# A change to a kernel

A Trainium2 kernel in raw Bass. Each change is traced through the code before it is run; then its result is given, and at the end why.

## The inputs

From the reference program:

~~~python
D_MODEL = 1024
BATCH = 1
SEQ = 256
DEPTH = 2
CHUNK = 64
N_META = 16
D_MIX = D_MODEL
D_POOL = D_MIX // 4
D_CONV = D_MIX // 4
D_RET = D_MIX - D_POOL - D_CONV
POOL_WINDOWS = (2, 4, 8, 16)
N_POOL_GROUPS = len(POOL_WINDOWS)
POOL_GROUP = D_POOL // N_POOL_GROUPS
CONV_WIDTH = 31
RET_HEADS = 4
RET_HEAD_DIM = D_RET // RET_HEADS
ROPE_BASE = 10000.0
D_FF = ((8 * D_MODEL // 3 + 63) // 64) * 64
D_IN = D_POOL + 2 * D_CONV + 4 * D_RET
DEEPNORM_ALPHA = (2.0 * DEPTH) ** 0.25
DEEPNORM_BETA = (8.0 * DEPTH) ** -0.25
LN_EPS = 1e-5
HEAD_DIM = 64
Q_BLOCK = 128
EPS = 1e-6
NEG_INF = -1e30
A_HEADS = 8
A_PATTERNS = ((128, 1), (512, 4), (2048, 16))
B_HEADS = 4
B_DK = 64
B_DV = 128
B_GATE_RANK = 16
B_GATE_TAU = 16.0
B_CHUNK = 64
C_HEADS = 8
C_KV_HEADS = 2
C_WINDOW = 128
D_HEADS = 8
D_Q_RANK = 384
D_KV_RANK = 256
D_NOPE = 64
D_ROPE = 32
D_V = 64
D_FF_2 = -(-8 * D_MODEL // (3 * 256)) * 256
L0_IN = sum(L0_IN_SIZES)
L0_MIX = A_HEADS * HEAD_DIM + B_HEADS * B_DV
def setup_inputs(seed=0):
    out = dict(first_inputs(seed))
    for name, value in second_inputs(seed + 1).items():
        if name != "x":
            out[name + "_2"] = value
    return out
def setup_inputs(seed=0):
    import zlib
    import numpy as np
    out = dict(_drawn_inputs(seed))
    spreads = {}
    factors = {'conv_db': 3.476,
     'conv_ln_b': 6.91,
     'norm_ffn_post_2': 3.329,
     'gla_norm_2': 3.473,
     'mla_q_norm_2': 8.0,
     'mla_kv_norm_2': 7.509}
    for name, (base, spread) in spreads.items():
        noise = np.random.default_rng([zlib.crc32(name.encode()), seed]).standard_normal(out[name].shape)
        drawn = base * np.exp(spread * noise) if base else spread * noise
        out[name] = __import__('jax').numpy.asarray(drawn.astype(out[name].dtype))
    for name, factor in factors.items():
        out[name] = (out[name] * factor).astype(out[name].dtype)
    return out
~~~

## The kernel

This version passes the check below. Parts that the changes do not touch are left out, as marked.

~~~python
from contextlib import ExitStack
import numpy as np
import concourse.bass as bass
from concourse import mybir
F32 = mybir.dt.float32
F32R = mybir.dt.float32r
I32 = mybir.dt.int32
ALU = mybir.AluOpType
ACT = mybir.ActivationFunctionType
AX = mybir.AxisListType
P = 128
D = 1024
KD = D // P
META = 16
SEQ = 256
T = META + SEQ
LAYERS = 2
FT = 22
# ... lines 19 to 21 left out
HEADS = 4
# ... lines 23 to 25 left out
UP_BLOCKS = 2 * KD
# ... lines 27 to 37 left out
BRANCH_FFN, BRANCH_MIX = 0.5 / ALPHA, 1.0 / ALPHA
# ... lines 39 to 41 left out
V_LN, V_PSC, V_CDB, V_CG, V_CB, V_GN, V_DW = 0, 48, 50, 52, 54, 56, 60
NV = V_DW + 2 * TAPS
U_ING, U_INB, U_RMS, U_GATEB, U_GLAN, U_QN, U_KVN = 0, 8, 16, 80, 82, 83, 86
# ... lines 45 to 52 left out
    def next(self, sem, by=1):
        self.skip(sem, by)
        return self.at(sem, 0)
# ... lines 56 to 59 left out
    def value(self, ahead, pairs=0, plus=0):
        return pairs * 2 + (self.c + ahead + plus)
# ... lines 62 to 65 left out
    def wslot(self, ahead):
        return (self.c + ahead + self.flip) % 2
def region(*spans):
    spans = [list(s) for s in spans]
    def take(size):
        size = -(-size // 32) * 32
        for s in spans:
            if s[1] - s[0] >= size:
                s[0] += size
                return s[0] - size
        raise AssertionError((size, spans))
    take.spans = spans
    return take
def pairs_of(eng, n, step, done=2):
# ... lines 80 to 86 left out
def forward(nc, a):
    with ExitStack() as ctx:
# ... lines 89 to 91 left out
        S = SEQ
# ... lines 93 to 111 left out
        g_hi = place("g_hi", [P, FT, T], F32R)
        glo_at = cursor[0]
        g_lo = place("g_lo", [P, FT, T], F32R)
        g_end = cursor[0]
        ones = place("ones", [P, P])
        ident = place("ident", [P, P])
        vec = place("vec", [P, LAYERS, NV])
        uvec = place("uvec", [P, NU])
        sinks = place("sinks", [P, 8])
# ... lines 121 to 146 left out
        one = placer(region((ghi_at + KD * T4, glo_at), (glo_at + KD * T4, g_end), (late_end, limit)))
# ... lines 148 to 172 left out
        table = placer(region((decay_at, rest_at)))
        rel_a = table("rel_a", [P, 2, S])
        logc = table("logc", [P, 2, S])
        rel_c = table("rel_c", [P, 2, S])
        mask_d = table("mask_d", [P, 2, S])
        tril = table("tril", [P, P])
        scan_m = table("scan_m", [P, S])
# ... lines 180 to 185 stand in the diff
        inv_s = table("inv_s", [P, S])
        q2 = table("q2", [P, 2, S])
        tok_s = table("tok_s", [P, 2])
# ... lines 189 to 191 left out
        both = placer(both_at)
        att_s = both("att_s", [P, 2, 2, S + 1])
        att_p = both("att_p", [P, 2, 2, S + 1])
        att_pT = both("att_pT", [P, 2, 4, P])
# ... lines 196 to 199 left out
        odd = placer(region(*both_at.spans))
# ... lines 201 to 220 left out
        qc = odd("qc", [P, 4, S])
        kdup = odd("kdup", [P, 2, S])
        vc = odd("vc", [P, 2, P])
        qd = odd("qd", [P, 8, S])
# ... lines 225 to 230 stand in the diff
            return ctx.enter_context(nc.semaphore(name))
        loaded = [sem(f"raw_loaded{i}") for i in range(2)]
        w_hi_done = sem("w_hi_done")
        w_ready = sem("w_ready")
# ... lines 235 to 237 left out
        chunk_used = sem("chunk_used")
# ... lines 239 to 244 left out
        tables_loaded = sem("tables_loaded")
# ... lines 246 to 311 left out
        mix_ready = sem("mix_ready")
# ... lines 313 to 318 left out
        rt_in = sem("rt_in")
        rt_ready = sem("rt_ready")
# ... lines 321 to 326 stand in the diff
        at_exp = sem("at_exp")
# ... lines 328 to 332 left out
        at_done = sem("at_done")
# ... lines 334 to 351 left out
        c_std = sem("c_std")
# ... lines 353 to 355 left out
        qd_ready = sem("qd_ready")
        qd_copied = sem("qd_copied")
        qd_roped = sem("qd_roped")
        kn_ready = sem("kn_ready")
        kn_copied = sem("kn_copied")
        vd_ready = sem("vd_ready")
        vd_copied = sem("vd_copied")
        kd_ready = sem("kd_ready")
# ... lines 364 to 367 left out
        act_seq = sem("act_seq")
# ... lines 369 to 375 left out
        def half(buf, hd, lo, n):
            return buf[64 * (hd % 2):64 * (hd % 2) + 64, hd // 2, lo:lo + n]
        def both_tiles(row, lo=0):
            return row[:, lo:T].rearrange("p (a n) -> p a n", a=1).broadcast_to([P, 2, T - lo])
        def xk(k):
            return h[:, k, META:T]
        class First:
# ... lines 383 to 388 stand in the diff
            v = u - 1 if u <= start else u - 2
            return v if v >= 0 and unit_banks(v, start)[0] is unit_banks(u, start)[0] else None
# ... lines 391 to 395 left out
        def _(sp):
# ... lines 397 to 400 left out
            sp.dma_start(x_tok[0:META, 2, :], a["x"][2 * P - META:SEQ, :]).then_inc(x_loaded[2], 16)
            sp.dma_start(ident[:], a["ident"]).then_inc(ident_loaded, 16)
            def load(src, blocks, ahead, pairs=0):
                slot = st.slot(ahead)
                sp.wait_ge(w_ready, st.value(ahead, pairs, 1))
                sp.dma_start(raw[:, slot, 0:blocks * P], src).then_inc(loaded[slot], 16)
# ... lines 407 to 443 left out
        def _(pool):
# ... lines 445 to 479 left out
            for l in range(LAYERS):
# ... lines 481 to 489 left out
                residual_sums(2)
# ... lines 491 to 497 stand in the diff
                for u in units:
                    t, b = UNITS[u % UN][0], u % 2
                    pool.wait_ge(at_inv, u + 1)
                    for e in range(2):
                        last = pool.tensor_scalar(att_p[:, b, e, 1:1 + P * (t + 1)],
# ... lines 503 to 514 stand in the diff
        @block.tensor
        def _(pe):
            seen, st, first = Seen(), Stream(), First()
            def mm3(out, w, x, first, last):
                pe.matmul(out, w[0], x[0], start=first, stop=False)
                pe.matmul(out, w[0], x[1], start=False, stop=False)
                return pe.matmul(out, w[1], x[0], start=False, stop=last)
            def wpair(slot, b, n=1):
                return w_hi[:, slot, b * P:(b + n) * P], w_lo[:, slot, b * P:(b + n) * P]
# ... lines 524 to 527 left out
            def chunk_is_split(ahead, pairs=0):
                return st.value(ahead, pairs, 3)
# ... lines 530 to 641 left out
            def ffn(n=T, shifted=0, prelude=False):
                def up(i, j, c=None):
# ... lines 644 to 666 left out
                    last.then_inc(chunk_used, 1)
# ... lines 668 to 672 left out
                    up(i, 1)
# ... lines 674 to 684 stand in the diff
                    lasts[0].then_inc(tile_ready, 1)
                    lasts[1].then_inc(chunk_used, 1)
            def project_out(n=T):
                for c in range(1, OUT_CHUNKS):
                    pe.wait_ge(w_ready, chunk_is_split(c))
                    for e in range(2):
# ... lines 691 to 699 left out
                        last.then_inc(chunk_used if e else tile_ready, 1)
# ... lines 701 to 799 left out
                def scores(hd):
                    for t, (lo, m) in enumerate(KTOK):
                        n = 3 * hd + t
                        if n >= 4:
                            pe.wait_ge(ret_p, seen.at(ret_p, n - 3))
                        pe.matmul(ps[n % 4][0:m, 0:T], kT[:, hd, lo:lo + m], qT[:, hd, :],
                                  start=True, stop=True).then_inc(ret_s, 1)
# ... lines 807 to 855 left out
            def attention(u, units, start, base, q, k, v, ready, v_ready):
# ... lines 857 to 866 left out
                if 0 <= u - 3 < units:
# ... lines 868 to 872 left out
                    if before is not None:
                        pe.wait_ge(at_done, base + before + 1)
# ... lines 875 to 880 left out
                if 0 <= u - 2 < units:
# ... lines 882 to 885 left out
                    if before is not None:
                        pe.wait_ge(at_tc, base + before + 1)
                    for e in range(2):
                        for kt in range(t + 1):
# ... lines 890 to 896 stand in the diff
                          lambda u, hd, t: half(ka, hd, 0, P * (t + 1)),
                          lambda u, hd, kt: va[:, kt, hd * 64:hd * 64 + 64],
                          lambda u: pe.wait_ge(z2_copied, 4 * (u // 2) + 2),
                          lambda u: pe.wait_ge(z2_copied, 4 if u < 4 else 12))
            def between(c):
                if c == 4:
                    pe.wait_ge(z2_copied, 7)
# ... lines 904 to 910 left out
            pe.wait_ge(at_done, UN)
# ... lines 912 to 933 left out
            for hd in range(5):
# ... lines 935 to 946 left out
                if hd:
                    pe.wait_ge(gla_sqd, hd)
                    pe.matmul(ps[hd - 1][:, 0:S], ones[:], g_sq[:, hd - 1, :], start=True, stop=True)\
                        .then_inc(gla_var, 1)
            pe.wait_ge(gla_done, 2)
# ... lines 952 to 982 stand in the diff
                        pe.wait_ge(c_sqd, g + 1)
                        if g:
                            pe.wait_ge(z2_copied, 25 + 6)
                        for k in range(n):
# ... lines 987 to 1002 stand in the diff
                                last = mm3(bank[:, t * 2 * P:(t + 1) * 2 * P], hpair(k, t * P, P),
                                           wpair(slot, 2 * k, 2), k == 0, k == KD - 1)
# ... lines 1005 to 1007 left out
                    last.then_inc(chunk_used if e else tile_ready, 1)
# ... lines 1009 to 1012 left out
            pe.wait_ge(z2_copied, 25 + 10)
            def latent(k, lo, n):
                return g_hi[:, k, lo:lo + n], g_lo[:, k, lo:lo + n]
            pe.wait_ge(w_ready, chunk_is_split(0))
            pe.wait_ge(c_ready, 5)
            for j in range(4):
                if j >= 2:
                    pe.wait_ge(kn_copied, j - 1)
# ... lines 1021 to 1053 stand in the diff
                pe.wait_ge(x_ready, k + 1)
                for t in range(2):
                    last = pe.transpose(ps[k][:, t * P:(t + 1) * P], h[:, k, META + t * P:META + (t + 1) * P],
                                        ident[:])
                last.then_inc(out_t, 1)
        @block.scalar
        def _(act):
            seen, st, first = Seen(), Stream(), First()
            def split_next(blocks, pairs=0, ahead=1, spare=False, part=None):
                if blocks:
                    slot, into = st.slot(ahead), w_hi[:, st.wslot(ahead)]
                    if spare:
                        into = wx_hi
                    act.wait_ge(loaded[slot], st.loads(ahead, pairs))
                    if part is not None:
                        act.wait_ge(chunk_used, st.value(ahead, pairs, -1))
                    elif not spare:
                        act.wait_ge(chunk_used, st.value(ahead, pairs))
                    lo = part * blocks // 2 * P if part else 0
                    hi = blocks // 2 * P if part == 0 else blocks * P
                    last = act.activation(into[:, lo:hi], raw[:, slot, lo:hi], ACT.Copy)
                    if part != 0:
                        last.then_inc(w_hi_done, 1)
# ... lines 1077 to 1266 left out
            def mix_split(k, n):
                act.activation(g_hi[:, k, first.lo:n], y[:, k, first.lo:n], ACT.Copy,
                               scale=BRANCH_MIX if n == T else 1.0)\
                    .then_inc(mix_hi, 1)
# ... lines 1271 to 1481 left out
            act.activation(k_tok[:].rearrange("p t j n -> p (t j n)"), ps[7][:, :], ACT.Copy).then_inc(gla_ktc, 1)
            act.wait_ge(at_done, UN)
# ... lines 1484 to 1486 left out
            for hd in range(6):
# ... lines 1488 to 1490 left out
                if 1 <= hd < 5:
                    act.wait_ge(gla_var, hd)
                    act.activation(g_std[:, hd - 1, :], ps[hd - 1][:, 0:S], ACT.Sqrt, scale=1.0 / P,
                                   bias=eps[:, 1:2]).then_inc(gla_std, 1)
                if hd >= 2:
                    act.wait_ge(gla_done, hd - 1)
                    mix_split(4 + hd - 2, S)
            project_out(S)
# ... lines 1499 to 1508 stand in the diff
            for k in range(5):
                last = act.activation(y[:, k, 0:S], cqkv[:, k, :], ACT.Square)
# ... lines 1511 to 1517 stand in the diff
                    last = act.activation(kdup[64 * e:64 * e + 64, kv, :], q2[64 * kv:64 * kv + 64, 1, :], ACT.Copy)
            last.then_inc(kdup_ready, 1)
            split_next(2 * KD, 0, 5)
            for g, width in enumerate((384, 256)):
                act.wait_ge(c_var, g + 1)
# ... lines 1523 to 1529 stand in the diff
                                      scale=tok_s[:, t:t + 1])
            last.then_inc(vc_ready, 1)
            for k in range(5):
# ... lines 1533 to 1585 stand in the diff
            post_norm()
            for k in range(KD):
                act.wait_ge(out_t, k + 1)
                act.activation(x_tok[:, 0:2, k * P:(k + 1) * P],
                               ps[k][:, 0:2 * P].rearrange("p (t n) -> p t n", t=2), ACT.Copy).then_inc(out_c, 1)
        @block.vector
        def _(dve):
            seen, st, first = Seen(), Stream(), First()
            def link(ins):
                ins.then_inc(dve_seq, 1)
                dve.wait_ge(dve_seq, seen.next(dve_seq))
            def split_next(blocks, pairs=0, ahead=1, spare=False):
                if blocks:
                    slot, n = st.slot(ahead), blocks * P
                    hi, lo = (wx_hi, wx_lo) if spare else (w_hi[:, st.wslot(ahead)], w_lo[:, st.wslot(ahead)])
                    dve.wait_ge(w_hi_done, st.value(ahead, pairs, 1))
                    dve.tensor_tensor(lo[:, 0:n], raw[:, slot, 0:n], hi[:, 0:n].bitcast(F32), ALU.subtract)\
                        .then_inc(w_ready, 1)
# ... lines 1604 to 1795 left out
                def take(c):
                    deferred_norm(c, q_ffn[:, c % 2], 2 * (c % 2), ps[2 * c:2 * c + 2], True)
# ... lines 1798 to 1900 left out
            def mix_split(tiles, n):
                lo = first.lo
                for k in tiles:
                    dve.wait_ge(mix_hi, seen.next(mix_hi))
                    dve.scalar_tensor_tensor(g_lo[:, k, lo:n], y[:, k, lo:n], BRANCH_MIX if n == T else 1.0,
                                             g_hi[:, k, lo:n].bitcast(F32), ALU.mult, ALU.subtract)\
                        .then_inc(mix_ready, 1)
# ... lines 1908 to 1936 left out
            for l in range(LAYERS):
# ... lines 1938 to 1953 left out
                def conv_tap(i):
# ... lines 1955 to 1960 left out
                    else:
                        ins = dve.scalar_tensor_tensor(out, u, w, out, ALU.mult, ALU.add)
# ... lines 1963 to 1973 left out
                def take(c):
                    z = 2 * c
                    if c == 2:
                        dve.wait_ge(z_copied, seen.at(z_copied, 2))
                    deferred_norm(c, q_in[:, c % 2], 2 * c, ps[z:z + 2], False)
# ... lines 1979 to 2066 left out
            def logits(u, low, add_bias):
                t, j = UNITS[u % UN]
                b, keys = u % 2, P * (t + 1)
                dve.wait_ge(at_s, u + 1)
                if u >= 2:
                    dve.wait_ge(at_exp, u - 1)
                if low == 0:
                    dve.tensor_copy(att_s[:, b, :, 0], sinks[:, 2 * j:2 * j + 2])
                start = UN if u < UN else 2 * UN
                link(add_bias(unit_banks(u, start), b, t, j, keys))
                dve.tensor_reduce(att_max[:, b, :], att_s[:, b, :, low:1 + keys], AX.X, ALU.max, negate=True)\
                    .then_inc(at_max, 1)
            def inverse(u):
                dve.wait_ge(at_exp, u + 1)
                dve.reciprocal(att_inv[:, u % 2, :], att_sum[:, u % 2, :]).then_inc(at_inv, 1)
            def sloped(rel):
                def add(banks, b, t, j, keys):
                    for e in range(2):
                        last = dve.scalar_tensor_tensor(att_s[:, b, e, 1:1 + keys], rel[:, t, 0:keys],
                                                        2.0 ** -(2 * j + e + 1), banks[e][:, 0:keys],
                                                        ALU.mult, ALU.add)
                    return last
                return add
# ... lines 2090 to 2095 left out
            def causal(banks, b, t, j, keys):
# ... lines 2097 to 2100 left out
            def in_stream(sizes, after, before, then):
                for c in range(len(sizes)):
                    before(c)
                    if c:
# ... lines 2105 to 2111 stand in the diff
                if 2 <= c < UN + 2:
                    logits(c - 2, 1, dilated)
                if 3 <= c < UN + 3:
# ... lines 2115 to 2167 left out
            for i in range(6):
# ... lines 2169 to 2177 left out
                if i >= 2:
                    mix_split((i + 2,), S)
            project_out(S)
            seen.skip(var_ready, 1)
# ... lines 2182 to 2192 stand in the diff
                    dve.wait_ge(chunk_used, st.value(c, 0, 2))
# ... lines 2194 to 2212 stand in the diff
            link(dve.reciprocal(gf[:, :, 0:S], sig[:, :, 0:S]))
            take(4, 0, qc[:, 0, :], scale=dev_s).then_inc(z2_copied, 1)
            for k in range(5):
                g, col = (0, U_QN + k) if k < 3 else (1, U_KVN + k - 3)
                dve.scalar_tensor_tensor(cqkv[:, k, :], cqkv[:, k, :], uvec[:, col:col + 1],
                                         gf[:, g, 0:S], ALU.mult, ALU.mult).then_inc(c_nrm, 1)
            take(4, 1, qc[:, 1, :], scale=dev_s).then_inc(z2_copied, 1)
            for k in range(5):
                dve.wait_ge(c_hi, k + 1)
# ... lines 2222 to 2254 stand in the diff
            post_norm(U_RMS + 56)
def tables():
# ... lines 2257 to 2263 left out
    seen = chunk[:, None] <= chunk[None, :]
# ... lines 2265 to 2270 left out
    ang = (np.arange(T, dtype=np.float32)[:, None] * inv[None, :]).T.astype(f8)
# ... lines 2272 to 2283 left out
    t["rel_c"] = by_tile(np.where((rel >= 0) & (rel <= 127), -rel, -1e30))
    t["mask_d"] = by_tile(np.where(rel >= 0, 0.0, -1e30))
    i = np.arange(P)
    t["tril"] = (i[:, None] <= i[None, :]) & (i[:, None] // 64 == i[None, :] // 64)
    t["scan_m"] = np.tile(np.arange(SEQ) % 64 != 0, (P, 1))
    half = 16
# ... lines 2290 to 2298 stand in the diff
    return w.reshape(k // P, P, n // cols, cols).transpose(2, 1, 0, 3)
# ... lines 2300 to 2318 left out
    return np.stack([g, u], axis=3).reshape(FT, P, UP_BLOCKS * P)
# ... lines 2320 to 2323 left out
def lay_out(i):
# ... lines 2325 to 2339 left out
    a["even_w"] = in_chunks(padded(i["ab_w_in_2"][0], D, 25 * P), EVEN_GROUPS, EVEN_ORDER)
# ... lines 2341 to 2347 stand in the diff
    w = i["mla_w_uq_2"][0].reshape(384, 8, 96)
    w = np.concatenate([w, w[:, :, 80:96], w[:, :, 64:80]], axis=2).reshape(384, 8 * P)
# ... lines 2350 to 2370 left out
        for col, name, n in ((V_PSC, "pool_scale", 2), (V_CDB, "conv_db", 2), (V_CG, "conv_ln_g", 2),
                             (V_CB, "conv_ln_b", 2), (V_GN, "ret_gn_g", 4)):
# ... lines 2373 to 2387 left out
    a["sinks"] = np.tile(i["swa_sinks_2"][0], (P, 1))
# ... lines 2389 to 2405 left out
~~~

## The check

Each version is built for the chip and then run in the instruction-level simulator with its race detector on. The run must end, and the outputs must be finite and agree with the reference within bounds. A version can fail by a data race, a semaphore race, a deadlock, NaN or inf, wrong values, a read of memory that it has not written, or a refusal by the build. The simulator fills memory that was never written with NaN and refuses most reads of bytes that still belong to an earlier tile.

## Change 1, to the kernel above

~~~diff
--- before.py
+++ after.py
@@ -180,6 +180,7 @@
         gup = table("gup", [P, 2, P])
         rcos = table("rcos", [P, S])
         rsin = table("rsin", [P, S])
+        rope_q = table("rope_q", [P, S])
         dev = table("dev", [P, S])
         var_e = table("var_e", [P, S])
         dev_s = table("dev_s", [P, S])
@@ -225,6 +226,13 @@
         kd = odd("kd", [P, 8, S])
         vd = odd("vd", [P, 2, 512])
         rt = odd("rt", [P, 2, S])
+        o_tok = odd("o_tok", [P, 2, 512])
+        o_max = odd("o_max", [P, 4, 8])
+        o_sum = odd("o_sum", [P, 4, 8])
+        o_inv = odd("o_inv", [P, 4, 8])
+        o_sink = odd("o_sink", [P, 2, 8])
+        n_sinks = odd("n_sinks", [P, 8])
+        c_max = odd("c_max", [P, 8, 2])
         cqkv = place("cqkv", [P, 5, S], offset=sq_at)
         ps = [ctx.enter_context(nc.psum_tensor(f"bank{i}", [P, 512], F32)) for i in range(8)]
         def sem(name):
@@ -321,6 +329,18 @@
         kq_ready = sem("kq_ready")
         kdup_ready = sem("kdup_ready")
         vc_ready = sem("vc_ready")
+        od_s = sem("od_s")
+        od_max = sem("od_max")
+        od_exp = sem("od_exp")
+        od_t = sem("od_t")
+        od_tc = sem("od_tc")
+        od_o = sem("od_o")
+        od_norm = sem("od_norm")
+        od_tt = sem("od_tt")
+        od_hi = sem("od_hi")
+        od_lo = sem("od_lo")
+        sink_in = sem("sink_in")
+        sink_exp = sem("sink_exp")
         z2_copied = sem("z2_copied")
         at_s = sem("at_s")
         at_max = sem("at_max")
@@ -383,6 +403,8 @@
             lo = 0
         UNITS = [(t, j) for j in range(4) for t in range(2)]
         UN = len(UNITS)
+        ODD_UNITS = [(p, t, slice(h, h + 3 - p, 2 - p)) for p in range(2) for t in range(2)
+                     for h in ((0, 2, 4, 6) if p else (0, 1, 4, 5))]
         def unit_banks(u, start):
             return ps[0:4] if u >= start and u % 2 else ps[4:8]
         def same_banks(u, start):
@@ -491,7 +513,7 @@
                 if l == LAYERS - 1:
                     for dst, name in ((rel_a, "rel_a"), (logc, "logc"), (rel_c, "rel_c"), (mask_d, "mask_d"),
                                       (tril, "tril"), (scan_m, "scan_m"), (gup, "gup"), (rcos, "rcos"),
-                                      (rsin, "rsin")):
+                                      (rsin, "rsin"), (rope_q, "rope_q")):
                         pool.dma_start(dst[:], a[name]).then_inc(tables_loaded, 16)
                 residual_sums(1)
             def divide(units):
@@ -503,12 +525,12 @@
                                                   att_p[:, b, e, 1:1 + P * (t + 1)],
                                                   att_inv[:, b, e:e + 1], None, ALU.mult)
                     last.then_inc(at_norm, 1)
-            for units in (range(UN), range(UN, 3 * UN)):
-                if units[0]:
+            for layer in range(2):
+                if layer:
                     add_tiles(squared, sq, S, KD)
                 else:
                     seen.skip(squared, KD)
-                divide(units)
+                    divide(range(UN))
                 add_tiles(squared, sq, S)
                 add_tiles(squared, sq, S, KD)
                 add_tiles(squared, sq, S)
@@ -674,11 +696,12 @@
                 st.c += FT
                 seen.skip(up_free, FT)
                 ffn_down(n)
-            def project_first(tiles, n=T):
+            def project_first(tiles, n=T, ready=mix_ready):
                 if 0 in tiles:
                     pe.wait_ge(w_ready, chunk_is_split(0))
                 for k in tiles:
-                    pe.wait_ge(mix_ready, seen.next(mix_ready))
+                    if ready is not None:
+                        pe.wait_ge(ready, seen.next(ready))
                     lasts = [mm3(ps[4 + e][:, first.lo:n], wpair(st.wslot(0), e * KD + k), gpair(k, n),
                                  k == 0, k == KD - 1) for e in range(2)]
                 if KD - 1 in tiles:
@@ -890,7 +913,7 @@
                             last = pe.transpose(unit_banks(u, start)[2][:, (2 * e + kt) * P:(2 * e + kt + 1) * P],
                                                 att_p[:, u % 2, e, 1 + kt * P:1 + (kt + 1) * P], ident[:])
                     last.then_inc(at_t, 1)
-            pe.wait_ge(tables_loaded, 16 * 9)
+            pe.wait_ge(tables_loaded, 16 * 10)
             squares_sum(S)
             def step_a(u):
                 attention(u, UN, UN, 0, lambda u, hd, t: half(qa, hd, t * P, P),
@@ -952,31 +975,75 @@
             project_first(range(KD), S)
             project_out(S)
             ffn_s()
-            def step_cd(u):
-                def ready(u):
-                    if u < UN:
-                        pe.wait_ge(z2_copied, 25 + 6 + u // 2 + 1)
-                        pe.wait_ge(kdup_ready, 1)
-                        if u == 0:
-                            pe.wait_ge(c_std, 2)
+            def scores(u):
+                p, t, heads = ODD_UNITS[u]
+                if p == 0:
+                    pe.wait_ge(z2_copied, 25 + 6 + (heads.start + 2) // 2 + 1)
+                    pe.wait_ge(kdup_ready, 1)
+                    if u == 0:
+                        pe.wait_ge(c_std, 2)
+                else:
+                    pe.wait_ge(qd_roped, heads.start + 2)
+                    pe.wait_ge(kd_ready, 1)
+                    pe.wait_ge(kn_copied, 4)
+                if u >= 2:
+                    pe.wait_ge(od_max if u < 10 else od_exp, u - 1)
+                for e, hd in enumerate(range(8)[heads]):
+                    out = ps[4 + u % 2][:, e * S:e * S + P * (t + 1)]
+                    if p == 0:
+                        last = pe.matmul(out, half(qc, hd, t * P, P),
+                                         kdup[64 * (hd % 2):64 * (hd % 2) + 64, hd // 4, 0:P * (t + 1)], start=True, stop=True)
                     else:
-                        pe.wait_ge(qd_roped, 2 * (u % UN // 2) + 2)
-                        pe.wait_ge(kd_ready, 1)
-                attention(u, 2 * UN, UN, UN,
-                          lambda u, hd, t: half(qc, hd, t * P, P) if u < UN else qd[0:96, hd, t * P:(t + 1) * P],
-                          lambda u, hd, t: kdup[64 * (hd % 2):64 * (hd % 2) + 64, hd // 4, 0:P * (t + 1)]
-                          if u < UN else kd[0:96, hd, 0:P * (t + 1)],
-                          lambda u, hd, kt: vc[:, kt, (hd // 4) * 64:(hd // 4) * 64 + 64]
-                          if u < UN else vd[:, kt, hd * 64:hd * 64 + 64], ready,
-                          lambda u: pe.wait_ge(vc_ready, 1))
+                        pe.matmul(out, qd[:, hd, t * P:(t + 1) * P], kd[:, hd, 0:P * (t + 1)],
+                                  start=True, stop=False)
+                        last = pe.matmul(ps[4 + u % 2][:, e * S + t * P:e * S + (t + 1) * P], ident[:],
+                                         mask_d[:, t, t * P:(t + 1) * P], start=False, stop=True)
+                last.then_inc(od_s, 1)
+            def transposes(u):
+                t = ODD_UNITS[u][1]
+                pe.wait_ge(od_exp, u + 1)
+                if u >= 2:
+                    pe.wait_ge(od_tc, u - 1)
+                for e in range(2):
+                    for kt in range(t + 1):
+                        o = (e * (t + 1) + kt) * P
+                        last = pe.transpose(ps[6 + u % 2][:, o:o + P], att_p[:, u % 2, e, kt * P:(kt + 1) * P], ident[:])
+                last.then_inc(od_t, 1)
+            def weighted(u):
+                p, t, heads = ODD_UNITS[u]
+                pe.wait_ge(od_tc, u + 1)
+                if p == 0:
+                    pe.wait_ge(vc_ready, 1)
+                    pe.wait_ge(z2_copied, 25 + 8)
+                else:
+                    pe.wait_ge(vd_copied, 2)
+                    pe.wait_ge(od_lo, t + 1)
+                for e, hd in enumerate(range(8)[heads]):
+                    for kt in range(t + 1):
+                        v = vd[:, kt, hd * 64:hd * 64 + 64] if p else vc[:, kt, (hd // 4) * 64:(hd // 4) * 64 + 64]
+                        last = pe.matmul(ps[2 + t][:, hd * 64:hd * 64 + 64], att_pT[:, u % 2, e * (t + 1) + kt, :], v,
+                                         start=kt == 0, stop=kt == t)
+                last.then_inc(od_o, 1)
+            def by_feature(p, t):
+                pe.wait_ge(od_norm, 2 * p + t + 1)
+                for k in range(4):
+                    last = pe.transpose(ps[2 + t][:, k * P:(k + 1) * P], o_tok[:, t, k * P:(k + 1) * P], ident[:])
+                last.then_inc(od_tt, 1)
+            def step(u):
+                if u < 16:
+                    scores(u)
+                if 0 <= u - 2 < 16:
+                    transposes(u - 2)
+                if 0 <= u - 3 < 16:
+                    weighted(u - 3)
             def between(c):
                 if c == 2:
                     pe.wait_ge(sum_in, seen.next(sum_in))
                 elif c == 3:
                     pe.wait_ge(inv_ready, 2)
-                    pe.wait_ge(z2_copied, 25 + 4)
+                    pe.wait_ge(z2_copied, 25 + 2)
                     for t in range(2):
-                        last = pe.matmul(ps[3][:, t:t + 1], inv_s[:, t * P:(t + 1) * P], ones[:, 0:1],
+                        last = pe.matmul(ps[1][:, t:t + 1], inv_s[:, t * P:(t + 1) * P], ones[:, 0:1],
                                          start=True, stop=True)
                     last.then_inc(tok_mm, 1)
                     for g, (k0, n) in enumerate(((0, 3), (3, 2))):
@@ -987,16 +1054,19 @@
                             last = pe.matmul(ps[4 + g][:, 0:S], ones[:], y[:, k0 + k, 0:S],
                                              start=k == 0, stop=k == n - 1)
                         last.then_inc(c_var, 1)
-                if c >= 4:
-                    step_cd(c - 4)
+                if c == 5:
+                    step(0)
+                    step(1)
             first_pair()
             for c in range(2, len(ODD_GROUPS)):
                 pe.wait_ge(w_ready, chunk_is_split(c))
                 for e in range(2):
                     z = 2 * c + e
                     if z >= 8:
-                        pe.wait_ge(z2_copied, 25 + (3, 1, 2, 7)[z - 8])
-                    bank, slot = ps[z if z < 8 else z % 3], st.wslot(c)
+                        pe.wait_ge(z2_copied, 25 + (3, 4, 1, 2)[z - 8])
+                    if z == 11:
+                        pe.wait_ge(vc_ready, 1)
+                    bank, slot = ps[z if z < 8 else (2, 3, 0, 1)[z - 8]], st.wslot(c)
                     if ODD_ORDER[z] in ODD_TOKEN:
                         for t in range(2):
                             for k in range(KD):
@@ -1021,33 +1091,41 @@
                 for k in range(2):
                     last = mm3(ps[j % 2][:, 0:S], wpair(st.wslot(0), 8 * k + j), latent(3 + k, 0, S), k == 0, k == 1)
                 last.then_inc(kn_ready, 1)
-            step_cd(2)
+                if j % 2:
+                    step(2 + j // 2)
             for t in range(2):
+                pe.wait_ge(kn_copied, 3 + t)
                 for k in range(2):
-                    last = mm3(ps[2 + t][:, 0:512], latent(3 + k, t * P, P), wpair(st.wslot(0), 8 * k + 4, 4),
+                    last = mm3(ps[t][:, 0:512], latent(3 + k, t * P, P), wpair(st.wslot(0), 8 * k + 4, 4),
                                k == 0, k == 1)
                 last.then_inc(chunk_used if t else vd_ready, 1)
-            step_cd(3)
-            pe.wait_ge(kn_copied, 4)
-            pe.wait_ge(vd_copied, 2)
-            for c in range(2):
-                pe.wait_ge(w_ready, chunk_is_split(1 + c))
-                for e in range(4):
-                    z = 4 * c + e
-                    if z >= 4:
-                        pe.wait_ge(qd_copied, z - 3)
-                    for k in range(3):
-                        last = mm3(ps[z % 4][:, 0:S], wpair(st.wslot(1 + c), 3 * e + k), latent(k, 0, S),
-                                   k == 0, k == 2)
-                    last.then_inc(chunk_used if e == 3 else qd_ready, 1)
-                    if e % 2:
-                        step_cd(4 + z // 2)
+                step(4 + t)
+            for z in range(8):
+                c, e = z // 4, z % 4
+                if e == 0:
+                    pe.wait_ge(w_ready, chunk_is_split(1 + c))
+                if z < 2:
+                    pe.wait_ge(vd_copied, z + 1)
+                else:
+                    pe.wait_ge(qd_roped, z - 1)
+                for k in range(3):
+                    last = mm3(ps[z % 2][:, 0:S], wpair(st.wslot(1 + c), 3 * e + k), latent(k, 0, S), k == 0, k == 2)
+                last.then_inc(chunk_used if e == 3 else qd_ready, 1)
+                if z % 2:
+                    step(6 + z // 2)
+                if z == 5:
+                    by_feature(0, 0)
             st.c += 3
-            pe.wait_ge(qd_copied, 8)
-            for u in range(UN, 2 * UN + 3):
-                step_cd(u)
-            pe.wait_ge(at_done, 3 * UN)
-            project_first(range(KD), S)
+            for u in range(10, 19):
+                step(u)
+                if u == 11:
+                    by_feature(0, 1)
+                if u == 16:
+                    by_feature(1, 0)
+            project_first(range(4), S, None)
+            by_feature(1, 1)
+            pe.wait_ge(od_lo, 4)
+            project_first(range(4, KD), S, None)
             project_out(S)
             ffn_s()
             for k in range(KD):
@@ -1499,10 +1577,25 @@
             new_residual(U_RMS + 16, False, UP_BLOCKS)
             ffn_s(UP_BLOCKS)
             new_residual(U_RMS + 32, True, UP_BLOCKS)
-            SCALE_D = 96 ** -0.5
             seen.skip(z2_copied, 25)
-            def step_cd(u):
-                attention(u, 2 * UN, UN, UN, lambda u: 0 if u < UN else 1, lambda u: 0 if u < UN else 4)
+            def weights(u):
+                p, t, heads = ODD_UNITS[u]
+                act.wait_ge(od_max, u + 1)
+                if u >= 2:
+                    act.wait_ge(od_t, u - 1)
+                for e, hd in enumerate(range(8)[heads]):
+                    src = ps[4 + u % 2][:, e * S:e * S + P * (t + 1)] if p else att_s[:, u % 2, e, 0:P * (t + 1)]
+                    col = slice(hd, hd + 1)
+                    last = act.activation(att_p[:, u % 2, e, 0:P * (t + 1)], src, ACT.Exp,
+                                          bias=o_max[:, 2 * p + t, col], accum_out=o_sum[:, 2 * p + t, col])
+                last.then_inc(od_exp, 1)
+            def sink_weights(t):
+                act.wait_ge(sink_in, t + 1)
+                act.activation(o_sink[:, t, :], o_sink[:, t, :], ACT.Exp).then_inc(sink_exp, 1)
+            def high_part(p, t):
+                act.wait_ge(od_tt, 2 * p + t + 1)
+                act.activation(g_hi[:, 4 * p:4 * p + 4, t * P:(t + 1) * P],
+                               ps[2 + t][:, :].rearrange("p (k n) -> p k n", n=P), ACT.Copy).then_inc(od_hi, 1)
             split_next(2 * KD, 0, 3)
             split_next(2 * KD, 0, 4)
             act.wait_ge(z2_copied, 25 + 5)
@@ -1511,7 +1604,7 @@
                 if k in (2, 4):
                     last.then_inc(c_sqd, 1)
             act.wait_ge(rt_in, 1)
-            act.activation(rt[64:96, 1, :], q2[96:128, 0, :], ACT.Copy).then_inc(rt_ready, 1)
+            act.activation(rt[64:128, 1, :], q2[0:64, 0, :], ACT.Copy).then_inc(rt_ready, 1)
             act.wait_ge(kq_ready, 1)
             for kv in range(2):
                 for e in range(2):
@@ -1523,7 +1616,7 @@
                 act.activation(sig[:, g, 0:S], ps[4 + g][:, 0:S], ACT.Sqrt, scale=1.0 / width,
                                bias=eps[:, 1:2]).then_inc(c_std, 1)
             act.wait_ge(tok_mm, 1)
-            act.activation(tok_s[:], ps[3][:, 0:2], ACT.Copy, scale=1.0 / P).then_inc(act_seq, 1)
+            act.activation(tok_s[:], ps[1][:, 0:2], ACT.Copy, scale=1.0 / P).then_inc(act_seq, 1)
             act.wait_ge(act_seq, 3)
             for t in range(2):
                 last = act.activation(vc[:, t, :], ps[7][:, (2 * t + 1) * P:(2 * t + 2) * P], ACT.Copy,
@@ -1533,53 +1626,44 @@
                 act.wait_ge(c_nrm, k + 1)
                 act.activation(g_hi[:, k, 0:S], cqkv[:, k, :], ACT.Copy).then_inc(c_hi, 1)
             split_next(16, 0, 6)
-            step_cd(0)
+            weights(0)
             seen.skip(tile_ready, 4)
             st.c += len(ODD_GROUPS)
             split_next(12, 0, 1)
-            step_cd(1)
+            weights(1)
             for j in range(4):
                 act.wait_ge(kn_ready, j + 1)
                 act.activation(kd[0:64, 2 * j, :], ps[j % 2][0:64, 0:S], ACT.Copy)
                 act.activation(kd[0:64, 2 * j + 1, :], ps[j % 2][64:128, 0:S], ACT.Copy).then_inc(kn_copied, 1)
-            step_cd(2)
+                if j % 2:
+                    weights(2 + j // 2)
             for t in range(2):
                 if t:
                     act.wait_ge(chunk_used, st.value(0, 0, 2))
                 else:
                     act.wait_ge(vd_ready, 1)
-                act.activation(vd[:, t, :], ps[2 + t][:, :], ACT.Copy).then_inc(vd_copied, 1)
+                act.activation(vd[:, t, :], ps[t][:, :], ACT.Copy).then_inc(vd_copied, 1)
+                if t == 0:
+                    weights(4)
             split_next(12, 0, 2)
-            step_cd(3)
-            for c in range(2):
-                if c:
-                    split_next(2 * KD, 0, 3)
-                    step_cd(5)
-                for e in range(4):
-                    z = 4 * c + e
-                    if e == 3:
-                        act.wait_ge(chunk_used, st.value(1 + c, 0, 2))
-                    else:
-                        act.wait_ge(qd_ready, 3 * c + e + 1)
-                    if z < 2:
-                        act.wait_ge(kd_ready, 1)
-                    else:
-                        act.wait_ge(qd_roped, z - 1)
-                    act.activation(qd[0:96, z, :], ps[z % 4][0:96, 0:S], ACT.Copy, scale=SCALE_D)
-                    act.activation(rt[64:96, z % 2, :], ps[z % 4][96:128, 0:S], ACT.Copy, scale=SCALE_D)\
-                        .then_inc(qd_copied, 1)
-                    if e == 1:
-                        step_cd(4 + 2 * c)
+            weights(5)
+            sink_weights(0)
+            weights(6)
+            split_next(2 * KD, 0, 3)
+            weights(7)
+            weights(8)
+            weights(9)
+            high_part(0, 0)
+            sink_weights(1)
+            weights(10)
+            weights(11)
+            high_part(0, 1)
+            split_next(2 * KD, 0, 4)
             st.c += 3
-            for u in range(UN - 1, 2 * UN + 3):
-                step_cd(u)
-                if UN + 4 <= u < UN + 8:
-                    act.wait_ge(at_done, 2 * UN)
-                    mix_split(u - UN - 4, S)
-            act.wait_ge(at_done, 3 * UN)
-            for k in range(4, KD):
-                mix_split(k, S)
-            split_next(2 * KD, 0, 1)
+            for u in range(12, 16):
+                weights(u)
+            high_part(1, 0)
+            high_part(1, 1)
             project_out(S)
             new_residual(U_RMS + 48, False, UP_BLOCKS)
             ffn_s(0)
@@ -2105,7 +2189,7 @@
                         split_next(sizes[c + 1] * KD if c + 1 < len(sizes) else after, 0, c + 1)
                     then(c)
                 st.c += len(sizes)
-            dve.wait_ge(tables_loaded, 16 * 9)
+            dve.wait_ge(tables_loaded, 16 * 10)
             dve.wait_ge(x0_ready, KD)
             pre_norm(U_RMS)
             def before(c):
@@ -2182,11 +2266,51 @@
             new_residual(U_RMS + 8, False, UP_BLOCKS)
             ffn_s(UP_BLOCKS)
             new_residual(U_RMS + 24, True, UP_BLOCKS)
-            def step_cd(u):
-                if u < 2 * UN:
-                    logits(UN + u, 0 if u < UN else 1, sloped(rel_c) if u < UN else causal)
-                if u >= 1:
-                    inverse(UN + u - 1)
+            def largest(u):
+                p, t, heads = ODD_UNITS[u]
+                b, keys, out = u % 2, P * (t + 1), o_max[:, 2 * p + t, heads]
+                bank = ps[4 + b]
+                dve.wait_ge(od_s, u + 1)
+                if p:
+                    dve.tensor_reduce(out, bank[:, :].rearrange("p (e n) -> p e n", e=2)[:, :, 0:keys], AX.X, ALU.max,
+                                      negate=True).then_inc(od_max, 1)
+                    return
+                if u >= 2:
+                    dve.wait_ge(od_exp, u - 1)
+                for e, hd in enumerate(range(8)[heads]):
+                    last = dve.scalar_tensor_tensor(att_s[:, b, e, 0:keys], rel_c[:, t, 0:keys], 2.0 ** -(hd + 1),
+                                                    bank[:, e * S:e * S + keys], ALU.mult, ALU.add)
+                link(last)
+                link(dve.tensor_reduce(c_max[:, u, :], att_s[:, b, :, 0:keys], AX.X, ALU.max, negate=True))
+                dve.tensor_tensor(out, c_max[:, u, :], n_sinks[:, heads], ALU.min).then_inc(od_max, 1)
+            def copied(u):
+                t = ODD_UNITS[u][1]
+                dve.wait_ge(od_t, u + 1)
+                if u >= 2:
+                    dve.wait_ge(od_o, u - 1)
+                n = 2 * (t + 1)
+                dve.tensor_copy(att_pT[:, u % 2, 0:n, :].rearrange("p a n -> p (a n)"), ps[6 + u % 2][:, 0:n * P])\
+                    .then_inc(od_tc, 1)
+            def sink_terms(t):
+                dve.tensor_tensor(o_sink[:, t, :], o_max[:, t, :], sinks[:], ALU.add).then_inc(sink_in, 1)
+            def by_sums(p, t):
+                i = 2 * p + t
+                dve.wait_ge(od_exp, 4 * i + 4)
+                if p == 0:
+                    dve.wait_ge(sink_exp, t + 1)
+                    link(dve.tensor_tensor(o_sum[:, i, :], o_sum[:, i, :], o_sink[:, t, :], ALU.add))
+                link(dve.reciprocal(o_inv[:, i, :], o_sum[:, i, :]))
+                dve.wait_ge(od_o, 4 * i + 4)
+                dve.tensor_tensor(o_tok[:, t, :].rearrange("p (a n) -> p a n", n=64),
+                                  ps[2 + t][:, :].rearrange("p (a n) -> p a n", n=64),
+                                  o_inv[:, i, :].rearrange("p (a n) -> p a n", n=1).broadcast_to([P, 8, 64]),
+                                  ALU.mult).then_inc(od_norm, 1)
+            def low_part(p, t):
+                dve.wait_ge(od_hi, 2 * p + t + 1)
+                hi = g_hi[:, 4 * p:4 * p + 4, t * P:(t + 1) * P]
+                dve.tensor_tensor(g_lo[:, 4 * p:4 * p + 4, t * P:(t + 1) * P],
+                                  ps[2 + t][:, :].rearrange("p (k n) -> p k n", n=P), hi.bitcast(F32),
+                                  ALU.subtract).then_inc(od_lo, 1)
             link(dve.tensor_scalar(dev_s[:], inv_s[:], 64 ** -0.5, None, ALU.mult))
             def take(c, e, dst, rows=slice(0, P), scale=inv_s):
                 if e or c < 2:
@@ -2194,19 +2318,21 @@
                 else:
                     dve.wait_ge(tile_ready, seen.next(tile_ready))
                 z = 2 * c + e
-                return dve.tensor_tensor(dst, ps[z if z < 8 else z % 3][rows, 0:S], scale[rows, :], ALU.mult)
+                bank = ps[z if z < 8 else (2, 3, 0, 1)[z - 8]]
+                return dve.tensor_tensor(dst, bank[rows, 0:S], scale[rows, :], ALU.mult)
             for z in range(5):
                 take(z // 2, z % 2, cqkv[:, z, :]).then_inc(z2_copied, 1)
-            take(2, 1, rt[64:96, 0, :], slice(64, 96))
-            take(2, 1, q2[96:128, 0, :], slice(96, 128)).then_inc(rt_in, 1)
+            take(2, 1, rt[64:128, 0, :], slice(64, 128))
+            take(2, 1, q2[0:64, 0, :], slice(0, 64)).then_inc(rt_in, 1)
             dve.wait_ge(rt_in, 1)
-            dve.tensor_tensor(rt[64:96, 0, :], rt[64:96, 0, :], rcos[64:96, :], ALU.mult).then_inc(z2_copied, 1)
+            dve.tensor_tensor(rt[64:128, 0, :], rt[64:128, 0, :], rcos[64:128, :], ALU.mult).then_inc(z2_copied, 1)
+            dve.tensor_scalar(n_sinks[:], sinks[:], -1.0, None, ALU.mult)
             split_next(2 * KD, 0, 4)
             take(3, 0, q2[:, 1, :]).then_inc(kq_ready, 1)
             dve.wait_ge(rt_ready, 1)
-            link(dve.tensor_tensor(rt[64:96, 1, :], rt[64:96, 1, :], rsin[64:96, :], ALU.mult))
+            link(dve.tensor_tensor(rt[64:128, 1, :], rt[64:128, 1, :], rsin[64:128, :], ALU.mult))
             for hd in range(8):
-                last = dve.tensor_tensor(kd[64:96, hd, :], rt[64:96, 0, :], rt[64:96, 1, :], ALU.add)
+                last = dve.tensor_tensor(kd[64:128, hd, :], rt[64:128, 0, :], rt[64:128, 1, :], ALU.add)
             last.then_inc(kd_ready, 1)
             split_next(2 * KD, 0, 5)
             dve.wait_ge(c_std, 2)
@@ -2222,33 +2348,62 @@
                 dve.tensor_tensor(g_lo[:, k, 0:S], cqkv[:, k, :], g_hi[:, k, 0:S].bitcast(F32),
                                   ALU.subtract).then_inc(c_ready, 1)
             split_next(16, 0, 6)
-            step_cd(0)
-            for e in range(2):
-                take(5, e, qc[:, 2 + e, :], scale=dev_s).then_inc(z2_copied, 1)
+            take(5, 0, qc[:, 2, :], scale=dev_s).then_inc(z2_copied, 1)
+            largest(0)
+            take(5, 1, qc[:, 3, :], scale=dev_s).then_inc(z2_copied, 1)
             st.c += len(ODD_GROUPS)
-            step_cd(1)
+            def rotated(z):
+                if z % 4 == 3:
+                    dve.wait_ge(chunk_used, st.value(1 + z // 4, 0, 2))
+                else:
+                    dve.wait_ge(qd_ready, 3 * (z // 4) + z % 4 + 1)
+                dve.tensor_tensor(qd[:, z, :], ps[z % 2][:, 0:S], rope_q[:], ALU.mult).then_inc(qd_roped, 1)
             split_next(12, 0, 1)
-            step_cd(2)
+            largest(1)
+            for u in range(2, 5):
+                largest(u)
+                copied(u - 2)
+            sink_terms(0)
             split_next(12, 0, 2)
-            step_cd(3)
-            for z in range(8):
-                if z == 4:
-                    split_next(2 * KD, 0, 3)
-                    step_cd(5)
-                dve.wait_ge(qd_copied, z + 1)
-                dve.tensor_tensor(qd[64:96, z, :], qd[64:96, z, :], rcos[64:96, :], ALU.mult)
-                link(dve.tensor_tensor(rt[64:96, z % 2, :], rt[64:96, z % 2, :], rsin[64:96, :], ALU.mult))
-                dve.tensor_tensor(qd[64:96, z, :], qd[64:96, z, :], rt[64:96, z % 2, :], ALU.add)\
-                    .then_inc(qd_roped, 1)
-                if z in (1, 5):
-                    step_cd(4 + z // 2)
+            largest(5)
+            copied(3)
+            rotated(0)
+            rotated(1)
+            largest(6)
+            copied(4)
+            rotated(2)
+            rotated(3)
+            split_next(2 * KD, 0, 3)
+            by_sums(0, 0)
+            largest(7)
+            copied(5)
+            rotated(4)
+            rotated(5)
+            largest(8)
+            copied(6)
+            rotated(6)
+            rotated(7)
+            largest(9)
+            copied(7)
+            sink_terms(1)
+            low_part(0, 0)
+            largest(10)
+            copied(8)
+            by_sums(0, 1)
+            largest(11)
+            copied(9)
+            low_part(0, 1)
+            split_next(2 * KD, 0, 4)
             st.c += 3
-            for u in range(UN - 1, 2 * UN + 1):
-                step_cd(u)
-                if UN + 4 <= u < UN + 8:
-                    mix_split((u - UN - 4,), S)
-            mix_split(range(4, KD), S)
-            split_next(2 * KD, 0, 1)
+            for u in range(12, 18):
+                if u < 16:
+                    largest(u)
+                copied(u - 2)
+                if u == 14:
+                    by_sums(1, 0)
+            low_part(1, 0)
+            by_sums(1, 1)
+            low_part(1, 1)
             project_out(S, None, True)
             new_residual(U_RMS + 40, False, UP_BLOCKS)
             ffn_s(0)
@@ -2290,9 +2445,13 @@
     freqs = (10000.0 ** (-np.arange(half, dtype=np.float32) / np.float32(half))).astype(np.float32)
     ang = (np.arange(SEQ, dtype=np.float32)[:, None] * freqs[None, :]).T.astype(f8)
     c, s = np.zeros((P, SEQ)), np.zeros((P, SEQ))
-    c[64:96] = np.concatenate([np.cos(ang), np.cos(ang)])
-    s[64:96] = np.concatenate([-np.sin(ang), np.sin(ang)])
+    cos, sin = np.concatenate([np.cos(ang), np.cos(ang)]), np.concatenate([-np.sin(ang), np.sin(ang)])
+    c[64:96], c[96:128] = cos, sin
+    s[64:96], s[96:128] = sin, cos
     t["rcos"], t["rsin"] = c, s
+    q = np.ones((P, SEQ))
+    q[64:96], q[96:128] = cos, sin
+    t["rope_q"] = q * 96 ** -0.5
     return {k: np.ascontiguousarray(v, dtype=np.float32) for k, v in t.items()}
 def blocks(w, cols=P):
     k, n = w.shape
@@ -2341,7 +2500,9 @@
     w = i["cd_w_in_2"][0]
     odd = np.zeros((D, 12 * P), np.float32)
     odd[:, :1408] = w[:, :1408]
-    odd[:, 1408 + 64:1408 + 96] = w[:, 1408:1440]
+    odd[:, 1408 + 32:1408 + 64] = odd[:, 1408 + 64:1408 + 96] = w[:, 1408:1440]
+    odd[:, 1408:1408 + 16] = w[:, 1424:1440]
+    odd[:, 1408 + 16:1408 + 32] = w[:, 1408:1424]
     odd[:, 1408 + 96:1408 + 112] = w[:, 1424:1440]
     odd[:, 1408 + 112:1408 + 128] = w[:, 1408:1424]
     a["odd_w"] = in_chunks(odd, ODD_GROUPS, ODD_ORDER)
~~~

### Trace

1. The hunks, in order.
- New table `rope_q`.
- New `odd` buffers: `o_tok`, `o_max`, `o_sum`, `o_inv`, `o_sink`, `n_sinks`, `c_max`.
- Twelve semaphores (`od_*`, `sink_*`), and `ODD_UNITS`.
- Pool loads a tenth table and divides only for the even layer.
- PE: `project_first` gets `ready`. New `scores`/`transposes`/`weighted`/`by_feature`. z=8..11 go to banks 2, 3, 0, 1, token scale sums to bank 1, and kn, vd and q to banks 0/1.
- ScalarE: `weights`, `sink_weights`, `high_part`, and a new split order.
- VectorE: `largest`, `copied`, `sink_terms`, `by_sums`, `low_part`, `rotated`.
- Host: `rcos`/`rsin` rows 96:128, `rope_q`, and duplicated rope columns in `odd`.

2. Tables. The Pool list has nine names plus `rope_q`, so ten DMAs give 160, and both printed waits are `16 * 10`. The totals of the `table` and `odd` regions rest on left-out lines. The growth is 1 KiB, and about 4.6 KiB in `odd`.

3. Is the rope algebra intact? Columns 0:32 hold (x2,x1), 32:64 (x1,x2), 64:96 (x1,x2), 96:128 (x2,x1). `rt[64:128,0]` is (x1,x2 | x2,x1); `rt[64:128,1]`, from `q2[0:64]`, is (x2,x1 | x1,x2). With c = cos | (-s,s) and s = (-s,s) | cos, both halves of `kd` equal the rotated key R. For q, rows 64:96 are (x1,x2)·cos and rows 96:128 are (x2,x1)·(-s,s). Against R twice, their sum is the rotated query times R. Rows 0:64 get ones, and all get 96^-0.5. The 128-row product equals the old 96-row one, and every row of `kd` and `qd` is written.

4. Projection banks. z=8 in bank 2 waits 25+3, z=9 in bank 3 waits 25+4, z=10 in bank 0 waits 25+1, and z=11 in bank 1 waits 25+2. Bank 1 also held the `tok_mm` sums. ScalarE reads them before `vc_ready`, and z=11 waits for that. `take` uses the same map. kn j=0,1 follow 25+10; vd t waits `kn_copied` 3+t; q z<2 waits `vd_copied`, and later z waits `qd_roped` z-1. Each names the last reader.

5. Units. p=0 gives heads (0,2),(1,3),(4,6),(5,7); p=1 gives adjacent pairs. The q wait for start 0 or 1 is 25+8, for 4 or 5 it is 25+10, which covers head 6 or 7. Both heads of a p=0 unit read the same 64 rows, so two row tiles do not meet in one bank, a case the Trainium skill's PSUM page warns of. Slopes `2.0 ** -(hd + 1)` match the old ones.

6. Score bank reuse. Units 2..9 wait `od_max` u-1: the previous user, unit 0..7, is read only by VectorE. Units 10..15 wait `od_exp` u-1, because ScalarE reads units 8 onward. `att_s` is guarded by `od_exp`, `att_p` by `od_t`, banks 6/7 by `od_tc`, and `att_pT` by `od_o`, each at u-1.

7. Is the mask add sound? The first matmul has `start=True` over `keys` columns, and the second adds `ident.T @ mask_d` on columns e*S+t*P with `start=False`. The second head starts only after the first head's group is finished. The PSUM page says `first_mm` clears bits, not data, so head 0's result stays. In t=1, columns 0:128 get no stop flag; that page says `last_mm` has no observable effect. In `weighted`, each head's group also finishes before the next starts.

8. Softmax. Bias = min(-max, -sink), and `o_sink` = exp(sink-max) is added to `o_sum`. `sink_terms(0)` follows `largest(4)`, whose `link` comes after unit 3's write. `sink_terms(1)` follows `copied(7)`, whose `od_t` 8 chains back through `od_exp` 8 to `od_max` 8. `n_sinks` is written before later links, so its first read in `largest(0)` is ordered.

9. Deadlock, first trips. Scores 0 and 1 run at c=5 after `take(4,1)`. VectorE needs z=10 for `take(5,0)`, then `od_s` 1, and neither needs `take(5,1)`. Step 2 needs `od_max` 1 and `od_exp` 1. ScalarE's `weights(1)` precedes the kn copies and needs `largest(1)`, whose score is already issued. Step 3's `weighted(0)` needs `copied(0)`, after `largest(2)`, whose score is in step 2.

10. Middle trip. z=0,1, then step 6, which needs `od_max` 5, `od_exp` 5 and `od_tc` 4; the last comes from `copied(3)`, before `rotated(0)`. z=2,3 need `qd_roped` 1,2. Split 3 follows z=3 on both engines, and PE needs nothing from it meanwhile. `by_sums(0,0)` needs `od_o` 4 from step 6. Step 8 needs `qd_roped` 2 and `od_tc` 6, already due. Then `by_feature(0,0)` needs `od_norm` 1.

11. Step 11 needs `od_exp` 10, `od_tc` 9 and `od_lo` 1. VectorE issues `low_part(0,0)` before `largest(10)`, and its `od_hi` 1 comes from ScalarE after `weights(9)`. `by_sums(0,1)` needs `sink_exp` 2 and `od_o` 8 from step 10. `low_part(0,1)` needs `od_tt` 2 and `weights(11)`, both supplied by step 11. Tail: `copied(15)` needs step 17, `weighted(15)` is step 18, `by_sums(1,1)` needs `od_o` 16. No cycle shows.

12. Does `high_part(0,0)` overwrite latents that z=6,7 still read? `by_feature(0,0)` is issued at z=5, so `od_tt` alone leaves this open. But ScalarE first does `weights(9)`, needing `od_max` 10, hence `od_s` 10 from scores issued after z=7. The Trainium skill's TensorE page says MATMULs complete in program order. That closes it, and `g_lo` follows through `od_hi`.

13. The `mix_ready` waits removed by `project_first(range(4), S, None)`: `weighted(12)` already waited for `od_lo` 2, covering tiles 0..3 of both t. Tiles 4..7 have `od_lo` 4. Banks 4/5 were last read by `weights(14)` and `weights(15)`, and `transposes(15)` waited `od_exp` 16. Reuse of `o_tok[:, 0]` by `by_sums(1,0)` follows `low_part(0,0)`, so its transposes are done.

14. Streams. Splits 1, 2, 3 and 4 before `st.c += 3` equal the old 1, 2, 3 and then 1. `rotated(3)` and `rotated(7)` wait `chunk_used` for chunks 1 and 2; the others wait `qd_ready` 1..6. The counts agree.

15. No fault is found. The riskiest new access is the `g_hi` overwrite of step 12, closed by `od_max` 10 in `weights(9)`. The remaining risk is region space and left-out lines. The forecast is a pass.

Verdict before the run: it passes the check (chance of passing: 82 in 100).

### Result

The version passed the check.

## Why change 1 passed

A near version failed with a data race:

~~~text
PsumBankConflict: PSUM bank conflict (core 0): PE WRITE(bank4) and the earlier PE WRITE(bank4) both use PSUM bank 4, partitions 0-31, and nothing orders them: the earlier instruction is PE instruction #10836 and engine PE is only synchronized with PE instructions through #10811. PSUM collision: two Tensor Engine matmuls from different row tiles (stationary operands at SBUF partitions 0 and 64, tiling mode 64x128) write the same PSUM bank quadrant (partitions 0-127 and 0-127) without ordering. The PE array runs different row tiles of one tiling mode concurrently; on trn2 this is NRT error 1004 (PSUM_COLLISION) at 4 or more fp32 columns per matmul and silently wrong sums at 1-2 columns.
[cut]
~~~

From that version to this one (the hunks that bear on the fault; 7 others are left out):

~~~diff
--- before.py
+++ after.py
@@ -404,5 +404,6 @@
         UNITS = [(t, j) for j in range(4) for t in range(2)]
         UN = len(UNITS)
-        ODD_UNITS = [(p, t, j) for p in range(2) for t in range(2) for j in range(4)]
+        ODD_UNITS = [(p, t, slice(h, h + 3 - p, 2 - p)) for p in range(2) for t in range(2)
+                     for h in ((0, 2, 4, 6) if p else (0, 1, 4, 5))]
         def unit_banks(u, start):
             return ps[0:4] if u >= start and u % 2 else ps[4:8]
@@ -976,21 +977,21 @@
             ffn_s()
             def scores(u):
-                p, t, j = ODD_UNITS[u]
+                p, t, heads = ODD_UNITS[u]
                 if p == 0:
-                    pe.wait_ge(z2_copied, 25 + 6 + j + 1)
+                    pe.wait_ge(z2_copied, 25 + 6 + (heads.start + 2) // 2 + 1)
                     pe.wait_ge(kdup_ready, 1)
                     if u == 0:
                         pe.wait_ge(c_std, 2)
                 else:
-                    pe.wait_ge(qd_roped, 2 * j + 2)
+                    pe.wait_ge(qd_roped, heads.start + 2)
                     pe.wait_ge(kd_ready, 1)
                     pe.wait_ge(kn_copied, 4)
                 if u >= 2:
                     pe.wait_ge(od_max if u < 10 else od_exp, u - 1)
-                for e in range(2):
-                    hd, out = 2 * j + e, ps[4 + u % 2][:, e * S:e * S + P * (t + 1)]
+                for e, hd in enumerate(range(8)[heads]):
+                    out = ps[4 + u % 2][:, e * S:e * S + P * (t + 1)]
                     if p == 0:
                         last = pe.matmul(out, half(qc, hd, t * P, P),
-                                         kdup[64 * e:64 * e + 64, hd // 4, 0:P * (t + 1)], start=True, stop=True)
+                                         kdup[64 * (hd % 2):64 * (hd % 2) + 64, hd // 4, 0:P * (t + 1)], start=True, stop=True)
                     else:
                         pe.matmul(out, qd[:, hd, t * P:(t + 1) * P], kd[:, hd, 0:P * (t + 1)],
~~~

The likeliest break was bank 4 or 5 in `scores`, where both heads of a p = 0 unit now share `ps[4 + u % 2]`. Each is a 64-row matmul whose operands start at partition `64 * (hd % 2)`. `slice(h, h + 3 - p, 2 - p)` with starts 0, 1, 4, 5 gives heads (0,2), (1,3), (4,6), (5,7), so one unit stays on one row tile.

The near version took `2 * j + e`, which for j = 0 is heads 0 and 1, with operands at partitions 0 and 64 and both outputs in one bank. Its message names just that: bank 4, stationary operands at partitions 0 and 64, tiling mode 64x128. The message does not name source lines; the p = 0 `pe.matmul(out, half(qc, hd, t * P, P), ...)` pair of one unit is likely.

The deciding rule stands in the message and on the Trainium skill's PSUM page: different row tiles of one tiling mode may not write one bank quadrant at the same time, and issue order does not separate them.

In the kernel before the change, the readers took `banks[e]`, so each head had its own bank. Across units, bank 4 carries only even heads and bank 5 only odd heads while p = 0, and `od_max` u-1 orders each reuse. The p = 1 matmuls use all 128 rows.

The trace in hindsight. The forecast was right. Step 5 decided it: it listed the head pairs and saw that "Both heads of a p=0 unit read the same 64 rows", the property the near version lacked. Its waits recount correctly: 25+8 for starts 0 and 1, 25+10 for 4 and 5.

Step 2 is false in "about 4.6 KiB": the `odd` buffers add 4096 + 3·128 + 64 + 32 + 64 = 4640 bytes, 4.53 KiB. It changed nothing.

Step 2 also left the region totals open, as they rest on left-out lines; the pass settles that they fit. Step 9 places scores at c = 5, but where `between` is called is left out; the pass settles that no deadlock arose in that run. Nothing about a chip run was shown: not run.

To carry over. When a change puts two matmuls of fewer than 128 contraction rows into one PSUM bank, compare the start partitions of their operands.
